# A change to a kernel

A Trainium2 kernel in raw Bass. Each change is traced through the code before it is run; then its result is given, and at the end why.

## The inputs

From the reference program:

~~~python
D_MODEL = 1024
BATCH = 1
SEQ = 1024
DEPTH = 1
DEC_BATCH = 8
DEC_SEQ = 4
PAST_LEN = 2048
PAGE_SIZE = 128
H_A = 8
DH_A = 64
W_A = H_A * DH_A
Q_BLOCK = 128
H_B = 8
DH_B = 64
W_B = H_B * DH_B
DECAY_LORA = 64
AAA_LORA = 64
GATE_LORA = 128
GN_EPS = 64e-5
N_GROUPS = 4
EXPERTS_PER_GROUP = 8
N_EXPERTS = N_GROUPS * EXPERTS_PER_GROUP
TOP_K_IN_GROUP = 2
D_EXPERT = 256
ROUTE_BLOCK = 256
NORM_EPS = 1e-6
FOX_COLS = 3 * W_A + H_A
RW_COLS = 3 * W_B + DECAY_LORA + AAA_LORA + GATE_LORA
GATE_COLS = 2 * D_MODEL
IN_COLS = FOX_COLS + RW_COLS + GATE_COLS
FOX_SPLITS = (W_A, 2 * W_A, 3 * W_A)
RW_SPLITS = (W_B, 2 * W_B, 3 * W_B, 3 * W_B + DECAY_LORA, 3 * W_B + DECAY_LORA + AAA_LORA)
kernel_name = "fox_rwkv7_hier_moe_step"
~~~

The reference program's inputs, by name, type and shape:

~~~text
x_prompt: float32 [1, 1024, 1024]
x_sample: float32 [8, 4, 1024]
cache_k: float32 [1, 160, 128, 8, 64]
cache_v: float32 [1, 160, 128, 8, 64]
cache_logf: float32 [1, 160, 128, 8]
page_table: int32 [8, 16]
state_wkv: float32 [1, 8, 8, 64, 64]
state_shift: float32 [1, 8, 1792]
norm_mix: float32 [1, 1024]
w_in: float32 [1, 1024, 5384]
b_f: float32 [1, 8]
mu_rw: float32 [1, 1792]
w0: float32 [1, 512]
w2: float32 [1, 64, 512]
a0: float32 [1, 512]
a2: float32 [1, 64, 512]
g2: float32 [1, 128, 512]
k_k: float32 [1, 512]
k_a: float32 [1, 512]
r_k: float32 [1, 8, 64]
lnx_w: float32 [1, 512]
lnx_b: float32 [1, 512]
p_a: float32 [1, 512, 1024]
p_b: float32 [1, 512, 1024]
w_o: float32 [1, 1024, 1024]
norm_ffn: float32 [1, 1024]
w_grp: float32 [1, 1024, 4]
w_exp: float32 [1, 1024, 32]
we_gate: float32 [1, 32, 1024, 256]
we_up: float32 [1, 32, 1024, 256]
we_down: float32 [1, 32, 256, 1024]
norm_final: float32 [1024]
~~~

## The kernel

This version passes the check below. Parts that the changes do not touch are left out, as marked.

~~~python
from contextlib import ExitStack, contextmanager
from itertools import accumulate
import numpy as np
import concourse.bass as bass
from concourse import mybir
P = 128
D = 1024
KD = D // P
SEQ, NB, TS = 1024, 8, 4
NS = NB * TS
NT = SEQ + NS
TT = SEQ // P
NTT = TT + 1
H, DH, W = 8, 64, 512
HP = H // 2
PAST, PAGE = 2048, 128
# ... lines 17 to 19 left out
EARLY = 2
RW = 3 * W + 64 + 64 + 128
FOX = 3 * W + H
# ... lines 23 to 39 stand in the diff
F32, BF16, I32 = mybir.dt.float32, mybir.dt.bfloat16, mybir.dt.int32
ALU, ACT = mybir.AluOpType, mybir.ActivationFunctionType
X = mybir.AxisListType.X
ds = bass.ds
VEC_FIELDS = [("norm_mix", 8), ("norm_ffn", 8), ("mu", 14), ("w0", 4), ("a0", 4), ("k_k", 4), ("k_a", 4),
              ("r_k", 4), ("lnx_w", 4), ("lnx_b", 4), ("b_f", 1)]
VEC_AT, _n = {}, 0
for _name, _k in VEC_FIELDS:
# ... lines 48 to 54 stand in the diff
    head = np.arange(P) // DH
    out["head_ones"] = (head[:, None] == head[None, :]).astype(np.float32)
# ... lines 57 to 70 stand in the diff
    out["own_past"] = np.concatenate([np.where(o, 0.0, NEG) for o in own], 1).astype(np.float32)
    q, tok = np.arange(P) % NS, np.arange(NS)[None, :]
    same = q[:, None] // TS == tok // TS
    out["seq_upper"] = (same & (q[:, None] < tok)).astype(np.float32)
    out["seq_upper_diag"] = (same & (q[:, None] <= tok)).astype(np.float32)
# ... lines 76 to 92 left out
class Steps:
    def __init__(self, sem):
        self.sem, self.n = sem, 0
    def done(self, ins):
# ... lines 97 to 100 left out
    def then(self, eng, ins):
        self.done(ins)
        self.settle(eng)
def build(nc, a, upto=99):
    with ExitStack() as ctx:
# ... lines 106 to 108 left out
        def sem(name):
            if name not in e.sems:
                e.sems[name] = nc.alloc_semaphore(name=name)
            return e.sems[name]
        e.sem = sem
        e.sb = lambda name, shape, dt=F32: ctx.enter_context(nc.sbuf_tensor(name, shape, dt))
        e.steps = {n: Steps(ctx.enter_context(nc.semaphore(f"{n}_steps"))) for n in ("dve", "act", "pool", "pe")}
# ... lines 116 to 120 left out
        e.ones = e.sb("ones", [P, SEQ])
# ... lines 122 to 124 left out
        e.c_rows = nc.dram_tensor("c_rows", (H, SEQ), F32, kind="Internal").ap()
        dram = lambda name, shape, dt=F32: nc.dram_tensor(name, shape, dt, kind="Internal").ap()
        e.CAP = NT
        e.table_d = dram("expert_table", (NE * e.CAP, 4), I32)
# ... lines 129 to 134 stand in the diff
        e.oaT = rows[:, KD * NT:].rearrange("p (k n) -> p k n", k=HP)
        e.x1 = rows[:, 0:NTT * D].rearrange("p (t d) -> p t d", t=NTT)
        e.beside_x1 = rows[:, NTT * D:]
        for n, stage in enumerate(STAGES):
            if n <= upto:
                stage(e)
            if len(e.sems) > 100:
                nc.clear_and_free_semaphores(list(e.sems.values()))
# ... lines 143 to 145 left out
def memory(e):
    with ExitStack() as ctx:
        sb = lambda name, shape, dt=F32: ctx.enter_context(e.nc.sbuf_tensor(name, shape, dt))
        ps = lambda name, shape, dt=F32: ctx.enter_context(e.nc.psum_tensor(name, shape, dt))
# ... lines 150 to 160 left out
BG = 4
CHUNKS = NPG // 2
SLOTS = [x for _g in range(NB // BG) for x in ([("keys", _g, _n) for _n in range(CHUNKS)] + [("first", _g, 0)]
                                              + [("values", _g, _n) for _n in range(CHUNKS)])]
def stage_fox(e):
    nc, a, sem = e.nc, e.a, e.sem
    N3 = NT // 3
    st = e.steps["dve"]
    UNITS_A = [(p, t) for p in range(HP) for t in TILE_ORDER]
    NU = len(UNITS_A)
    vec_loaded, const_loaded, table_loaded = sem("vec_loaded"), sem("const_loaded"), sem("table_loaded")
    x_loaded = [sem(f"x_loaded{k}") for k in range(KD)]
    w_loaded = [sem(f"qk_w_loaded{b}") for b in range(4)]
# ... lines 174 to 178 left out
    made, qk_act, qk_dve = sem("qk_made"), sem("qk_act"), sem("qk_dve")
# ... lines 180 to 197 left out
    with memory(e) as (sb, ps), nc.Block() as block:
# ... lines 199 to 211 left out
        spare = v_tok[:].rearrange("p t n -> p (t n)")
# ... lines 213 to 233 left out
        half = lambda s: slice(64 * s, 64 * s + 64)
# ... lines 235 to 262 left out
        def _(sp):
# ... lines 264 to 277 left out
            def load_page(i):
# ... lines 279 to 281 left out
                src = (a["cache_kT"][ds(n, 1)].squeeze(0) if is_key(i)
# ... lines 283 to 324 left out
        def _(pool):
            pages_of = lambda cache: cache.rearrange("n p h d -> (n p) (h d)") if len(cache.shape) == 4 else cache.rearrange("n p x -> (n p) x")
            rows = a["cache_v"].shape[0] * PAGE
# ... lines 328 to 357 left out
            for x in range(len(SLOTS)):
                kind, g, n = SLOTS[x]
# ... lines 360 to 364 left out
        def _(pe):
# ... lines 366 to 665 left out
        def _(dve):
# ... lines 667 to 680 left out
            dve.tensor_copy(e.identb[:], e.c("ident"))
# ... lines 682 to 702 left out
            for j in range(2, 2 * HP):
                dve.wait_ge(made, j + 1)
                dve.tensor_copy(qk[:, j, 2 * N3:NT], sets[j % 2][:, 2, 0:N3]).then_inc(qk_dve, 1)
                if j == HP:
                    dve.wait_ge(qs_zero, 1)
                    dve.wait_ge(qk_dve, HP)
                    for s in range(2):
                        for p in range(HP):
                            col = (2 * p + s) * TS
# ... lines 712 to 759 left out
            def normalise(u, s):
                n, mine = (UNITS_A[u][1] + 1) * P, stat[:, u % 2, s]
                dve.wait_ge(exped, 2 * u + s + 1)
                st.then(dve, dve.reciprocal(mine[:, 2:3], mine[:, 1:2]))
                dve.tensor_scalar(prob[:, u % 2, s, 0:n], prob[:, u % 2, s, 0:n], mine[:, 2:3], None,
                                  ALU.mult).then_inc(weighed, 1)
# ... lines 766 to 779 left out
            def keep_out(g, y):
                dve.wait_ge(d_turned, 2 * g + y + 1)
                for s in range(2):
                    for j in range(2):
# ... lines 784 to 786 left out
                        ins = dve.tensor_copy(e.oaT[half(s), p, at:at + BG * TS].rearrange("p (b t) -> p b t", b=BG),
# ... lines 788 to 820 left out
            def slot(x):
                kind, g, n = SLOTS[x]
# ... lines 823 to 848 left out
def stage_rwkv_front(e):
    nc, a, sem = e.nc, e.a, e.sem
# ... lines 851 to 856 left out
    e.alpha, e.beta = e.rw[:, 14:18], e.rw[:, 18:22]
    e.rho, e.gamma, e.val = e.u[:, 0:4], e.u[:, 4:8], e.u[:, 8:12]
    e.chunk_decay = rw("chunk_decay", [P, HP, NCH])
    w_loaded = [sem(f"rw_w_loaded{b}") for b in range(2)]
    made, kept = sem("rw_made"), sem("rw_kept")
    loaded, shifted, stored = sem("lora_loaded"), sem("rw_shifted"), sem("shift_stored")
    last_kept = sem("shift_kept")
    tanh_done, sg, sa, gl_done = sem("rw_tanh"), sem("rw_sig_z"), sem("rw_sig_a"), sem("rw_sig_g")
    made_z, made_a, sq_done, made_s = sem("rw_made_z"), sem("rw_made_a"), sem("rw_sq"), sem("rw_made_s")
# ... lines 866 to 874 stand in the diff
        w = sb("rw_w", [P, 2, KD, P])
        lora = sb("lora_w", [P, W])
        old = sb("shift_old", [P, 14, NB])
        last = sb("shift_last", [P, 14, NB + 1])
        t0, t2, t3, t4 = (sb(f"rw_t{n}", [P, NT]) for n in (0, 2, 3, 4))
        t1s = [sb(f"rw_t1_{b}", [P, NT]) for b in range(2)]
        keep = sb("keep", [P, NT], BF16)
        pp = [ps(f"rw_pp{b}", [P, 2, 512]) for b in range(2)]
# ... lines 883 to 888 stand in the diff
            sp.dma_start(w[:, 1], a["w_in"][8 + ORDER[1]]).then_inc(w_loaded[1], 16)
# ... lines 890 to 908 stand in the diff
                if u >= 2:
                    pe.wait_ge(kept, u - 1)
# ... lines 911 to 917 left out
                mm.then_inc(made, 1)
                if u in at_z:
                    p = at_z[u]
                    if p:
                        pe.wait_ge(sum_kept, p)
# ... lines 923 to 925 left out
                    quarter_products(lora[0:64, p * P:(p + 1) * P], e.u[0:64, 12]).then_inc(made_z, 1)
# ... lines 927 to 930 left out
                if u in at_s:
# ... lines 932 to 934 left out
                    quarter_products(e.c("head_ones"), t2[:]).then_inc(made_s, 1)
                if u in at_b:
                    p = at_b[u]
# ... lines 938 to 943 stand in the diff
                n, half = divmod(u, 2)
                act.wait_ge(made, u + 1)
                act.copy(e.u[:, ORDER[n], half * HN:(half + 1) * HN].rearrange("p (c n) -> p c n", c=2),
                         pp[u % 2][:, :, 0:QN]).then_inc(kept, 1)
# ... lines 948 to 950 left out
                if u in at_z:
# ... lines 952 to 954 left out
                    act.wait_ge(made_z, p + 1)
                    act.activation(quarters(t0[:]), banks, ACT.Sigmoid, bias=e.v("w0")[:, p:p + 1]).then_inc(sg, 1)
                if u in at_a:
                    p = at_a[u]
                    if p >= 2:
                        act.wait_ge(pair_done, p - 1)
                    act.wait_ge(made_a, p + 1)
                    act.activation(quarters(t1s[p % 2][:]), banks, ACT.Sigmoid, bias=e.v("a0")[:, p:p + 1]).then_inc(sa, 1)
# ... lines 963 to 965 left out
                    if p:
                        act.wait_ge(pair_done, p)
                    act.wait_ge(shifted, 3 + 2 * p)
                    act.activation(t2[:], e.gamma[:, p], ACT.Square, scale=e.v("k_k")[:, p:p + 1]).then_inc(sq_done, 1)
                if u in at_s:
                    p = at_s[u]
                    act.wait_ge(ss_max, p + 1)
                    act.activation(t2[:], t2[:], ACT.Sqrt).then_inc(rt, 1)
                if u - 2 in at_s:
# ... lines 975 to 977 left out
                    act.activation(t2[:], t3[:], ACT.Exp, scale=-1.0).then_inc(exps, 1)
                    act.activation(t1[:], t1[:], ACT.Exp)
                    act.wait_ge(exps, 2 * p + 1)
                    act.activation(t3[:], t3[:], ACT.Exp).then_inc(exps, 1)
                if u in at_b:
# ... lines 983 to 988 stand in the diff
            st.done(dve.memset(keep[:, 0:SEQ:C], 0.0))
            st.then(dve, dve.memset(keep[:, SEQ:NT:TS], 0.0))
# ... lines 991 to 1007 left out
            spare = e.alpha[:, HP - 1], e.beta[:, HP - 1]
# ... lines 1009 to 1012 left out
            for p in range(HP):
# ... lines 1014 to 1029 left out
                if p:
                    dve.wait_ge(made_b, p)
                dve.scalar_tensor_tensor(t4[:], r, e.v("r_k")[:, p:p + 1], k, ALU.mult, ALU.mult).then_inc(rk_ready, 1)
                dve.tensor_tensor(t1[:, m], t3[:, m], t0[:, m], ALU.subtract).then_inc(cum_ready, 1)
# ... lines 1034 to 1037 left out
                dve.tensor_tensor(k[:, m], k[:, m], t2[:, m], ALU.mult)
                dve.wait_ge(exps, 2 * p + 2)
                dve.tensor_tensor(e.alpha[:, p, m], e.alpha[:, p, m], t1[:, m], ALU.mult)
                dve.tensor_copy(e.chunk_decay[:, p], t3[:, C - 1:SEQ:C])
                dve.tensor_copy(e.sample_decay[:, p], t3[:, SEQ + TS - 1:NT:TS])
# ... lines 1043 to 1076 stand in the diff
        yp, zb = ps("scan_yp", [P, 512]), ps("scan_zb", [P, 512])
        xp, op = ps("scan_xp", [P, 2, HP, C]), ps("scan_op", [P, 2, HP, C])
# ... lines 1079 to 1097 stand in the diff
                j, third = divmod(x, 3)
                row, r = (j if kind == "gate" else 2 * KD + j), n % GATE_RING
                sp.dma_start(e.gate_d[row, :, third * GATE_N:(third + 1) * GATE_N], gate[:, r]).then_inc(gate_stored[r], 16)
                if kind == "gate" and third == 2 and j + 2 < 2 * KD:
                    sp.dma_start(gw[:, j % 2], a["w_in"][24 + j]).then_inc(w_loaded[j % 2], 16)
            sp.wait_ge(q["state_ready"], NCH + 1)
# ... lines 1104 to 1114 stand in the diff
            def units():
                for n, (kind, x) in enumerate(UNITS):
                    after(pe, q["unit_kept"], n - 1)
                    out = gp[n % 2]
                    j, third = divmod(x, 3)
                    at = slice(third * GATE_N, (third + 1) * GATE_N)
                    if kind == "gain":
# ... lines 1122 to 1132 stand in the diff
                        if k == KD - 1:
                            mm.then_inc(q["unit_made"], 1)
                        yield
            steps = units()
            def fill(count):
                for _ in range(count):
                    next(steps, None)
            def each(out, lhsT, rhs, start=True, stop=True):
                for p, hs in heads:
                    mm = pe.matmul(out(p, hs), lhsT(p, hs), rhs(p, hs), start=start, stop=stop)
                return mm
# ... lines 1144 to 1153 stand in the diff
                each(lambda p, hs: flat(g2[hs, p]), lambda p, hs: e.gamma[hs, p, at],
                     lambda p, hs: e.rw[hs, p:p + 15:14, at]).then_inc(q["made_g2"], 1)
# ... lines 1156 to 1176 stand in the diff
                pe.wait_ge(q["kept_g2"], 2 * c + 2)
                pe.wait_ge(q["state_ready"], c + 1)
                for p, hs in heads:
                    pe.matmul(xp[hs, 0, p], e.alpha[hs, p, at], state[hs, p], start=True, stop=False)
                    mm = pe.matmul(xp[hs, 0, p], mt[hs, b, p], vtok[hs, b, p], start=False, stop=True)
# ... lines 1182 to 1188 stand in the diff
                at = slice(c * C, c * C + C)
# ... lines 1190 to 1195 stand in the diff
                mm.then_inc(q["made_s"], 1)
                for p, hs in heads:
                    pe.matmul(op[hs, 0, p], e.rho[hs, p, at], state[hs, p], start=True, stop=False)
                    pe.matmul(op[hs, 0, p], rbt[hs, b, p], un[hs, p], start=False, stop=False)
                    mm = pe.matmul(op[hs, 0, p], rgt[hs, b, p], vtok[hs, b, p], start=False, stop=True)
                mm.then_inc(q["made_o"], 1)
            def turn(c):
                pe.wait_ge(q["gn_out"], c + 1)
                each(lambda p, hs: op[hs, 1, p], lambda p, hs: sqr[hs, p], lambda p, hs: ident[hs, hs]).then_inc(q["o_turned"], 1)
# ... lines 1205 to 1257 stand in the diff
                    after(act, gate_stored[n % GATE_RING], 16 * (n // GATE_RING))
                    act.copy(gate[:, n % GATE_RING], gp[n % 2][:, 0:GATE_N]).then_inc(q["unit_kept"], 1)
                    kept += 1
# ... lines 1261 to 1338 stand in the diff
                dve.reduce_sum(stat[:, 0], op[:, 0], X).then_inc(q["gn_sum"], 1)
                dve.wait_ge(q["gn_sum"], c + 1)
                dve.scalar_tensor_tensor(cent[:], stat[:, 0].unsqueeze(2).to_broadcast([P, HP, C]), -1.0 / DH, op[:, 0],
                                         ALU.mult, ALU.add).then_inc(q["gn_cent"], 1)
                dve.wait_ge(q["gn_cent"], c + 1)
                dve.tensor_tensor(sqr[:], cent[:], cent[:], ALU.mult).then_inc(q["gn_sq"], 1)
                dve.wait_ge(q["gn_sq"], c + 1)
                dve.reduce_sum(stat[:, 1], sqr[:], X).then_inc(q["gn_var"], 1)
            def normalise(c):
                dve.wait_ge(q["gn_root"], c + 1)
                dve.reciprocal(stat[:, 3], stat[:, 2]).then_inc(q["gn_rec"], 1)
                dve.wait_ge(q["gn_rec"], c + 1)
                dve.tensor_tensor(sqr[:], cent[:], stat[:, 3].unsqueeze(2).to_broadcast([P, HP, C]),
                                  ALU.mult).then_inc(q["gn_out"], 1)
            def add_gained(c):
                at = slice(c * C, c * C + C)
                dve.wait_ge(q["o_turned"], c + 1)
                for p in range(HP):
# ... lines 1357 to 1385 stand in the diff
    e.rw_mem.close()
    e.count = e.sb("count", [1, NE + 1], I32)
# ... lines 1388 to 1396 left out
    made, gated, summed, used = sem("mix_made"), sem("mix_gated"), sem("mix_summed"), sem("mix_used")
# ... lines 1398 to 1401 left out
    x_made, xo_kept, x_kept, x_turned, u_ready, l_made = (sem("rs_x_made"), sem("rs_xo_kept"), sem("rs_x_kept"), sem("rs_x_turned"), sem("rs_u_ready"),
# ... lines 1403 to 1407 left out
    NBK, HN = 4, SEQ // 2
    with memory(e) as (sb, ps), nc.Block() as block:
        wa, wb = sb("mix_wa", [P, 2, HP, P]), sb("mix_wb", [P, KD, HP, P])
        gate = sb("mix_gate", [P, 2, NT])
        gain = sb("rs_gain", [P, HP, NT])
        part = sb("mix_part", [P, 2, HN])
        empty = sb("empty", [P, NE * e.CAP // P * 4], I32)
        spare = e.xnT.rearrange("p k n -> p (k n)")
# ... lines 1416 to 1419 left out
        xs, cur, uv, bg = (by_token(x) for x in range(4))
# ... lines 1421 to 1424 left out
        ba, bb, bc = (ps(f"rs_{n}", [P, 512]) for n in ("grams", "xo", "tok"))
# ... lines 1426 to 1435 left out
        def _(sp):
# ... lines 1437 to 1459 left out
        def _(pool):
            pool.memset(empty[:], 1 << 24).then_inc(table_zero, 1)
        @block.tensor
        def _(pe):
            def product(n, weights, src):
# ... lines 1465 to 1474 left out
            ident = e.c("ident")
# ... lines 1476 to 1503 left out
            def lower(i):
                pe.wait_ge(u_ready, 2 * i + 2)
                src = cur if i else xs
# ... lines 1507 to 1514 left out
            def grow(p):
# ... lines 1516 to 1552 left out
        def _(act):
# ... lines 1554 to 1561 left out
        def _(dve):
            def keep_grams():
                mask = lambda name: e.c(name).unsqueeze(1).to_broadcast([P, HP, NS])
# ... lines 1565 to 1590 left out
            def mask_uv():
                dve.wait_ge(u_ready, 8)
                dve.wait_ge(tok_kept, 3)
                for p in range(HP):
                    ins = dve.tensor_tensor(uv_m[:, p], uv[:, p].unsqueeze(1).to_broadcast([P, NB, DH]),
# ... lines 1596 to 1608 left out
            def centre():
                dve.wait_ge(summed_heads, 1)
                st.then(dve, dve.scalar_tensor_tensor(flat(cent), sum_p, -1.0 / DH, flat(oT), ALU.mult, ALU.add))
                dve.tensor_tensor(sq, cent, cent, ALU.mult).then_inc(sq_in, 1)
# ... lines 1613 to 1683 left out
def stage_out_and_route(e):
    nc, a, sem = e.nc, e.a, e.sem
    st = e.steps["dve"]
    x_loaded = [sem(f"xr_loaded{b}") for b in range(3)]
    made, added, sq, std, rstd = sem("wo_made"), sem("x1_added"), sem("x1_sq"), sem("x1_std"), sem("x1_rstd")
# ... lines 1689 to 1694 left out
    kept = lambda name, shape: e.moe_w.enter_context(nc.sbuf_tensor(name, shape, F32))
# ... lines 1696 to 1699 left out
        spare = e.obT[:].rearrange("p h n -> p (h n)")
# ... lines 1701 to 1713 left out
        xp = [ps(f"x1_p{b}", [P, 2, 512]) for b in range(2)]
# ... lines 1715 to 1926 left out
def stage_moe(e):
    nc, a, sem = e.nc, e.a, e.sem
    NW, NG, TILES = 4, NE // 4, NE * R // P
# ... lines 1930 to 1933 left out
    ent_loaded, zero, turned, hT_act, hT_dve = (sem(f"moe_{n}") for n in ("ent_loaded", "zero", "turned", "hT_act", "hT_dve"))
    made_gu, silu, acted, a_turned, aT_ready = (sem(f"moe_{n}") for n in ("made_gu", "silu", "acted", "a_turned", "aT_ready"))
    made_y, y_act, y_dve = sem("moe_made_y"), sem("moe_y_act"), sem("moe_y_dve")
# ... lines 1937 to 1939 left out
        NL = NW - EARLY
# ... lines 1941 to 1951 left out
        hp, yp = ps("moe_hp", [P, 2, 512]), ps("moe_yp", [P, 2, 512])
        gu = [ps(f"moe_gu{b}", [P, 512]) for b in range(2)]
        ap = ps("moe_ap", [P, 512])
        half = KD // 2
        def after(eng, s, v):
            if v > 0:
                eng.wait_ge(s, v)
# ... lines 1959 to 2186 left out
    nc, a, sem = e.nc, e.a, e.sem
# ... lines 2188 to 2195 left out
        gain, junk = sb("gain", [P, D]), sb("f_junk", [P, D])
# ... lines 2197 to 2261 left out
        src = f[{"mu": "mu_rw"}.get(name, name)].reshape(-1)
        at = VEC_AT[name][0]
# ... lines 2264 to 2319 left out
~~~

## The check

Each version is built for the chip and then run in the instruction-level simulator with its race detector on. The run must end, and the outputs must be finite and agree with the reference within bounds. A version can fail by a data race, a semaphore race, a deadlock, NaN or inf, wrong values, a read of memory that it has not written, or a refusal by the build. The simulator fills memory that was never written with NaN and refuses most reads of bytes that still belong to an earlier tile.

## Change 1, to the kernel above

~~~diff
--- before.py
+++ after.py
@@ -23,17 +23,22 @@
 C = 64
 NCH = SEQ // C
 GATE_N, GATE_RING = NT // 3, 3
+SUB = 32
+HALF_CH = NCH // 2
+RING_T = 2
+SOLVE_STEPS = 6
 UNITS = []
-for _c in range(NCH):
-    if 6 <= _c < 12:
-        UNITS.append(("gain", 2 * (_c - 6)))
+for _c in range(1, NCH):
+    if 4 <= _c < 10:
+        UNITS.append(("gain", 2 * (_c - 4)))
     UNITS.append(("gate", 3 * _c))
-    if 6 <= _c < 12:
-        UNITS.append(("gain", 2 * (_c - 6) + 1))
+    if 4 <= _c < 10:
+        UNITS.append(("gain", 2 * (_c - 4) + 1))
     UNITS.extend([("gate", 3 * _c + 1), ("gate", 3 * _c + 2)])
-GAIN_STEPS = 3
-UNIT_STEPS = list(accumulate({"gate": KD, "gain": GAIN_STEPS}[_kind] for _kind, _ in UNITS))
-FILLS = ((0, 6, 0, 6, 2, 2, 1, 2, 1, 2, 1, 2, 1, 1), (3, 3, 3, 2, 2, 2, 1, 2, 1, 2, 2, 2, 1, 1))
+UNIT_STEPS = list(accumulate({"gate": KD, "gain": 1}[_kind] for _kind, _ in UNITS))
+FIRST_FILLS, FILLS, LAST_FILLS = (30, 34, 6), (7, 6, 6), (7, 4, 0)
+def fills_of(c):
+    return FIRST_FILLS if c == 0 else (FILLS if c < NCH else LAST_FILLS)
 NORM_EPS, GN_EPS = 1e-6, 64e-5
 NEG = -1.0e30
 EXP_HALF = float(np.exp(-0.5))
@@ -48,7 +53,6 @@
     VEC_AT[_name] = (_n, _n + _k)
     _n += _k
 NVEC = _n
-LEVELS = [1, 2, 4, 8, 16, 32]
 def shape_constants():
     out = {}
     out["ident"] = np.eye(P, dtype=np.float32)
@@ -57,14 +61,10 @@
     i, j = np.arange(P)[:, None], np.arange(P)[None, :]
     out["causal"] = np.where(j <= i, 0.0, NEG).astype(np.float32)
     t, s = (np.arange(P) % C)[:, None], np.arange(C)[None, :]
-    out["lower_eye"] = (t == s).astype(np.float32)
     out["upper"] = (t < s).astype(np.float32)
     out["upper_diag"] = (t <= s).astype(np.float32)
-    out["level0"] = -((t // 2 == s // 2) & (t % 2 == 1) & (s % 2 == 0)).astype(np.float32)
-    lv = [((s // (2 * z) == t // (2 * z)) & ((s // z) % 2 == 1) & ((t // z) % 2 == 0)).astype(np.float32)
-          for z in LEVELS]
-    lv[0] = -lv[0]
-    out["levels_t"] = np.concatenate(lv, 1)
+    out["minus_lower"] = -(s < t).astype(np.float32)
+    out["across"] = ((t < SUB) & (s >= SUB)).astype(np.float32)
     row, key = np.arange(P), np.arange(NS)
     own = [((row // NS)[:, None] + 4 * g == (key // TS)[None, :]) & ((row % TS)[:, None] >= (key % TS)[None, :])
            for g in range(2)]
@@ -129,6 +129,8 @@
         e.gate_d = dram("gate_rows", (2 * KD + HP, P, NT))
         e.xn_d = dram("xn_rows", (P, KD, NT))
         e.lf_d = dram("lf_rows", (H, NB * PAST))
+        e.l_d = dram("l_blocks", (2, 2, SUB, NCH, HP, SUB))
+        e.t_d = dram("t_blocks", (2, 2, 2, SUB, NCH, HP, SUB))
         e.h_d, e.y2_d = dram("h_rows", (NTT * P, D)), dram("y2", (2 * NT, D))
         rows = e.sb("rows", [P, (KD + HP) * NT])
         e.xnT = rows[:, 0:KD * NT].rearrange("p (k n) -> p k n", k=KD)
@@ -866,9 +868,12 @@
     ss_max, rt, exps, rk_ready, made_b, sum_kept = (sem("rw_ss_max"), sem("rw_root"), sem("rw_exps"),
                                                     sem("rw_rk"), sem("rw_made_b"), sem("rw_sum_kept"))
     cum_ready, pair_done = sem("rw_cum"), sem("rw_pair_done")
+    gate_kept, gate_stored = sem("rw_gate_kept"), sem("rw_gate_stored")
+    l_made, l_masked, l_stored = sem("rw_l_made"), sem("rw_l_masked"), sem("rw_l_stored")
     st = e.steps["dve"]
     ORDER = [12, 13] + [x for p in range(HP) for x in (HP + p, p)] + [2 * HP + p for p in range(HP)]
     NU, HN, QN = 2 * len(ORDER), NT // 2, NT // 4
+    GATES = 2
     BACK = (6, 7, 0, 1, 2, 3, 4, 5)
     at_z, at_a, at_s, at_b = ({u + 6 * p: p for p in range(HP)} for u in (4, 5, 6, 9))
     with memory(e) as (sb, ps), nc.Block() as block:
@@ -883,6 +888,9 @@
         qp = ps("rw_qp", [P, 4, 512])
         quarters = lambda x: x.rearrange("p (c n) -> p c n", c=4)
         banks = qp[:, :, 0:QN]
+        l_banks = [qp[:, x].rearrange("p (c h n) -> p c h n", c=2, h=HP) for x in range(4)]
+        l_stage = [x[:, 0:4 * HP * C].rearrange("p (c h n) -> p c h n", c=4, h=HP)
+                   for x in (t1s[0], t1s[1], t2, t4)]
         @block.sync
         def _(sp):
             sp.dma_start(w[:, 0], a["w_in"][8 + ORDER[0]]).then_inc(w_loaded[0], 16)
@@ -890,19 +898,52 @@
             sp.dma_start(old[:], a["shiftT"]).then_inc(loaded, 16)
             sp.dma_start(lora[0:64, :], a["w2"]).then_inc(loaded, 16)
             sp.dma_start(lora[64:P, :], a["a2"]).then_inc(loaded, 16)
-            for n in range(2, len(ORDER)):
+            for n in range(2, len(ORDER) + 1):
                 sp.wait_ge(made, 2 * (n - 1))
-                sp.dma_start(w[:, n % 2], a["w_in"][8 + ORDER[n]]).then_inc(w_loaded[n % 2], 16)
+                sp.dma_start(w[:, n % 2], a["w_in"][8 + ORDER[n] if n < len(ORDER) else 22]).then_inc(w_loaded[n % 2], 16)
+            def store_l(k):
+                sp.wait_ge(l_masked, 2 * k + 2)
+                for x in range(2):
+                    for b in range(2):
+                        at = slice(64 * x + SUB * b, 64 * x + SUB * b + SUB)
+                        sp.dma_start(e.l_d[x, b, :, 4 * k:4 * k + 4].rearrange("i c h j -> i (c h) j"),
+                                     l_stage[k][at].rearrange("p c h n -> p (c h) n")[:, :, SUB * b:SUB * b + SUB]
+                                     ).then_inc(l_stored, 16)
+            def store_gate(h):
+                sp.wait_ge(gate_kept, h + 1)
+                sp.dma_start(e.gate_d[0, :, h * HN:(h + 1) * HN], t3[:, h * HN:(h + 1) * HN]).then_inc(gate_stored, 16)
+            store_gate(0)
+            store_l(0)
+            store_l(1)
+            store_gate(1)
+            store_l(2)
+            store_l(3)
             sp.wait_ge(last_kept, len(ORDER))
             sp.dma_start(a["shift_out"], last[:]).then_inc(stored, 16)
             sp.wait_ge(stored, 16)
+            sp.wait_ge(gate_stored, 16 * GATES)
+            sp.wait_ge(l_stored, 16 * 16)
         @block.tensor
         def _(pe):
             def quarter_products(weights, source):
                 for c in range(4):
                     mm = pe.matmul(qp[:, c, 0:QN], weights, source[:, c * QN:(c + 1) * QN], start=True, stop=True)
                 return mm
-            for u in range(NU):
+            def lower_grams(g):
+                pe.wait_ge(pair_done, HP)
+                if g:
+                    pe.wait_ge(l_masked, 4 * g)
+                else:
+                    pe.wait_ge(sum_kept, HP)
+                for y in range(HALF_CH):
+                    at = slice((g * HALF_CH + y) * C, (g * HALF_CH + y + 1) * C)
+                    for p in range(HP):
+                        for s in range(2):
+                            hs = slice(64 * s, 64 * s + 64)
+                            mm = pe.matmul(l_banks[y // 2][hs, y % 2, p], e.alpha[hs, p, at], e.beta[hs, p, at],
+                                           start=True, stop=True)
+                mm.then_inc(l_made, 1)
+            for u in range(NU + GATES):
                 n, half = divmod(u, 2)
                 if half == 0:
                     pe.wait_ge(w_loaded[n % 2], 16 * (n // 2 + 1))
@@ -938,6 +979,8 @@
                     pe.wait_ge(ss_max, p + 1)
                     pe.wait_ge(rk_ready, p + 1)
                     quarter_products(e.c("head_ones"), t4[:]).then_inc(made_b, 1)
+                if u >= NU:
+                    lower_grams(u - NU)
         @block.scalar
         def _(act):
             for u in range(NU):
@@ -983,6 +1026,12 @@
                     p = at_b[u]
                     act.wait_ge(made_b, p + 1)
                     act.copy(quarters(e.obT[:, p]), banks).then_inc(sum_kept, 1)
+            act.wait_ge(pair_done, HP)
+            for h in range(GATES):
+                u = NU + h
+                act.wait_ge(made, u + 1)
+                act.copy(t3[:, h * HN:(h + 1) * HN].rearrange("p (c n) -> p c n", c=2),
+                         pp[u % 2][:, :, 0:QN]).then_inc(gate_kept, 1)
         @block.vector
         def _(dve):
             st.then(dve, dve.memset(keep[:], 1.0))
@@ -1043,34 +1092,52 @@
                 dve.tensor_tensor(r[:, m], r[:, m], t3[:, m], ALU.mult).then_inc(pair_done, 1)
             dve.wait_ge(pair_done, HP)
             dve.wait_ge(made_a, HP)
-            for p in range(HP):
+            def value(p):
                 shift(10 + p, (e.u[:, 12], t0[:])[p % 2])
                 dve.wait_ge(shifted, 11 + p)
                 dve.wait_ge(sum_kept, p + 1)
                 dve.tensor_tensor(e.obT[:, p], e.obT[:, p], e.val[:, p], ALU.mult)
+            def mask_lower(g):
+                mask = e.c("minus_lower").unsqueeze(1).to_broadcast([P, 2 * HP, C])
+                dve.wait_ge(l_made, g + 1)
+                if g:
+                    dve.wait_ge(made_b, HP)
+                for x in range(4):
+                    to = l_stage[2 * g + x // 2][:, x % 2 * 2:x % 2 * 2 + 2].rearrange("p c h n -> p (c h) n")
+                    dve.tensor_tensor(to, l_banks[x].rearrange("p c h n -> p (c h) n"), mask, ALU.mult).then_inc(l_masked, 1)
+            value(0)
+            value(1)
+            mask_lower(0)
+            value(2)
+            value(3)
+            mask_lower(1)
 def stage_rwkv_scan(e):
     nc, a, sem = e.nc, e.a, e.sem
     stored = sem("scan_stored")
-    names = ("made_g kept_g1 l_masked lt_ready t_ready masked made_g2 kept_g2 made_tok kept_tok kept_v made_y kept_y made_z "
+    names = ("made_g kept_g1 masked made_g2 kept_g2 made_tok kept_tok kept_v made_y kept_y made_z "
              "t_upd made_x kept_x made_u kept_u made_s made_o state_add state_ready gn_sum gn_cent gn_sq gn_var "
              "gn_root gn_rec gn_out o_turned o_stored unit_made unit_kept").split()
     q = {n: sem(f"scan_{n}") for n in names}
     w_loaded = [sem(f"gate_w_loaded{b}") for b in range(2)]
     gate_stored = [sem(f"gate_stored{s}") for s in range(GATE_RING)]
     g2_loaded = sem("scan_g2_loaded")
-    NL = len(LEVELS) - 1
+    ring_zero, blocks_loaded, solved, blocks_stored = (sem("ring_zero"), sem("blocks_loaded"), sem("blocks_solved"),
+                                                       sem("blocks_stored"))
+    turned, turned_stored = sem("blocks_turned"), sem("turned_stored")
+    t_loaded = [sem(f"t_loaded{r}") for r in range(RING_T)]
     with memory(e) as (sb, ps), nc.Block() as block:
         two = lambda name: sb(name, [P, 2, HP, C])
         rbt, mt, rgt = two("rbt"), two("mt"), two("rgt")
         btok, gtok, vtok = two("btok"), two("gtok"), two("vtok")
         tt = two("tt")
-        lt, ltm = sb("lt", [P, HP, C]), sb("ltm", [P, NL, HP, C])
-        tl, ys = sb("tl", [P, HP, C]), sb("ys", [P, HP, C])
-        xs, un = sb("xs", [P, HP, C]), sb("un", [P, HP, C])
+        ltm, ys, un = sb("ltm", [P, HP, C]), sb("ys", [P, HP, C]), sb("un", [P, HP, C])
         state, grown = sb("state_t", [P, HP, C]), sb("state_grown", [P, HP, C])
         cent, sqr = sb("gn_cent_t", [P, HP, C]), sb("gn_sqr", [P, HP, C])
         stat = sb("gn_stat", [P, 4, HP])
         gw = sb("gate_w", [P, 2, KD, P])
+        ring = sb("t_ring", [P, RING_T, 2, HP, C])
+        blocks, spare = sb("t_blocks_sb", [P, SUB, SUB]), sb("t_spare", [P, SUB // 2, SUB])
+        xs = e.ones[:, P:P + HP * C].rearrange("p (h n) -> p h n", h=HP)
         g2w = e.ones[:, W:2 * W]
         gate = e.u[:, 12, 0:GATE_RING * GATE_N].rearrange("p (s n) -> p s n", s=GATE_RING)
         b1, b2 = ps("scan_b1", [P, 512]), ps("scan_b2", [P, 512])
@@ -1079,19 +1146,21 @@
         gp = [ps(f"gate_p{b}", [P, 512]) for b in range(2)]
         pair_of = lambda bank: bank[:].rearrange("p (h x n) -> p h x n", h=HP, x=2)
         halves = lambda bank: bank[:].rearrange("p (x h n) -> p x h n", x=2, h=HP)
-        g1, g2, zp = pair_of(b1), pair_of(b2), pair_of(zb)
-        tk, lv = halves(b1), halves(zb)
+        g1, g2 = pair_of(b1), pair_of(b2)
+        tk = halves(b1)
+        yt, vt = halves(yp)[:, 0], halves(yp)[:, 1]
+        zt = halves(zb)[:, 0]
         heads = [(p, slice(64 * s, 64 * s + 64)) for p in range(HP) for s in range(2)]
         bc = lambda x: x.unsqueeze(1).to_broadcast([P, HP, C])
         flat = lambda x: x.rearrange("p a n -> p (a n)")
-        ypv = yp[:, 0:HP * C].rearrange("p (h n) -> p h n", h=HP)
+        t_rows, t_cols = (lambda c: ring[:, c % RING_T, 0]), (lambda c: ring[:, c % RING_T, 1])
         def after(eng, s, v):
             if v > 0:
                 eng.wait_ge(s, v)
         @block.sync
         def _(sp):
-            for j in range(2):
-                sp.dma_start(gw[:, j], a["w_in"][22 + j]).then_inc(w_loaded[j], 16)
+            for j in range(1, 3):
+                sp.dma_start(gw[:, j % 2], a["w_in"][22 + j]).then_inc(w_loaded[j % 2], 16)
             sp.dma_start(g2w, a["g2"]).then_inc(g2_loaded, 16)
             for n, (kind, x) in enumerate(UNITS):
                 sp.wait_ge(q["unit_kept"], n + 1)
@@ -1104,11 +1173,49 @@
             sp.dma_start(a["wkv_prompt"], state[:]).then_inc(stored, 16)
             sp.wait_ge(stored, 16)
             for s in range(GATE_RING):
-                sp.wait_ge(gate_stored[s], 16 * ((len(UNITS)) // GATE_RING))
+                sp.wait_ge(gate_stored[s], 16 * ((len(UNITS) + GATE_RING - 1 - s) // GATE_RING))
         @block.gpsimd
         def _(pool):
+            quarters = [(x, b, slice(32 * (2 * x + b), 32 * (2 * x + b) + 32)) for x in range(2) for b in range(2)]
+            def load_blocks(g):
+                if g:
+                    pool.wait_ge(blocks_stored, 64 * g)
+                    pool.wait_ge(turned, 2 * g)
+                for x, b, at in quarters:
+                    src = e.l_d[x, b, :, g * HALF_CH:(g + 1) * HALF_CH].rearrange("i c h j -> (c h) i j")
+                    pool.dma_start(blocks[at], src).then_inc(blocks_loaded, 16)
+            def store_blocks(g):
+                to = lambda kind, x, b: e.t_d[kind, x, b, :, g * HALF_CH:(g + 1) * HALF_CH].rearrange("i c h j -> (c h) i j")
+                pool.wait_ge(solved, g + 1)
+                for x, b, at in quarters:
+                    pool.dma_start(to(0, x, b), blocks[at]).then_inc(blocks_stored, 16)
+                for y in range(2):
+                    pool.wait_ge(turned, 2 * g + y + 1)
+                    for x, b, at in quarters:
+                        pool.dma_start(to(1, x, b)[:, y * SUB // 2:(y + 1) * SUB // 2], spare[at]).then_inc(turned_stored, 16)
+            def load_ring(c):
+                r, g = c % RING_T, c // HALF_CH
+                pool.wait_ge(blocks_stored, 64 * (g + 1))
+                pool.wait_ge(turned_stored, 128 * (g + 1))
+                if c >= RING_T:
+                    pool.wait_ge(q["t_upd"], c - RING_T + 1)
+                else:
+                    pool.wait_ge(ring_zero, 1)
+                for kind in range(2):
+                    for x, b, _ in quarters:
+                        at, col = slice(64 * x + SUB * b, 64 * x + SUB * b + SUB), slice(SUB * b, SUB * b + SUB)
+                        pool.dma_start(ring[at, r, kind, :, col], e.t_d[kind, x, b, :, c]).then_inc(t_loaded[r], 16)
+            load_blocks(0)
+            pool.memset(ring[:], 0.0).then_inc(ring_zero, 1)
             pool.tensor_copy(e.sample[:, 0:12], e.rw[:, 0:12, SEQ:NT])
             pool.tensor_copy(e.sample[:, 14:22], e.rw[:, 14:22, SEQ:NT])
+            store_blocks(0)
+            for c in range(NCH):
+                if c == RING_T:
+                    load_blocks(1)
+                if c == HALF_CH:
+                    store_blocks(1)
+                load_ring(c)
         @block.tensor
         def _(pe):
             ident = e.c("ident")
@@ -1122,11 +1229,10 @@
                         pe.wait_ge(g2_loaded, 16)
                         pe.matmul(out[:, 0:GATE_N], g2w[:, j * P:(j + 1) * P], e.u[:, 13, at], start=True,
                                   stop=True).then_inc(q["unit_made"], 1)
-                        for _ in range(GAIN_STEPS):
-                            yield
+                        yield
                         continue
                     if third == 0:
-                        pe.wait_ge(w_loaded[j % 2], 16 * (j // 2 + 1))
+                        pe.wait_ge(w_loaded[j % 2], 16 * ((j + 1) // 2))
                     for k in range(KD):
                         mm = pe.matmul(out[:, 0:GATE_N], gw[:, j % 2, k, :], e.xnT[:, k, at],
                                        start=(k == 0), stop=(k == KD - 1))
@@ -1144,10 +1250,9 @@
             def grams(c):
                 at = slice(c * C, c * C + C)
                 after(pe, q["kept_tok"], 2 * c)
-                after(pe, q["t_upd"], NL * c)
+                after(pe, q["kept_v"], c)
                 each(lambda p, hs: flat(g1[hs, p]), lambda p, hs: e.beta[hs, p, at], lambda p, hs: e.rw[hs, p:p + 15:14, at])
-                each(lambda p, hs: lv[hs, 0, p], lambda p, hs: e.alpha[hs, p, at], lambda p, hs: e.beta[hs, p, at])
-                each(lambda p, hs: lv[hs, 1, p], lambda p, hs: e.val[hs, p, at], lambda p, hs: ident[hs, hs]).then_inc(q["made_g"], 1)
+                each(lambda p, hs: vt[hs, p], lambda p, hs: e.val[hs, p, at], lambda p, hs: ident[hs, hs]).then_inc(q["made_g"], 1)
             def grams2(c):
                 at = slice(c * C, c * C + C)
                 after(pe, q["kept_g2"], 2 * c)
@@ -1156,21 +1261,20 @@
             def tokens(c):
                 at = slice(c * C, c * C + C)
                 pe.wait_ge(q["kept_g1"], c + 1)
+                pe.wait_ge(q["masked"], c + 1)
                 each(lambda p, hs: tk[hs, 0, p], lambda p, hs: e.beta[hs, p, at], lambda p, hs: ident[hs, hs])
                 each(lambda p, hs: tk[hs, 1, p], lambda p, hs: e.gamma[hs, p, at], lambda p, hs: ident[hs, hs]).then_inc(q["made_tok"], 1)
-            def level_y(c, l):
-                if l == 0:
-                    pe.wait_ge(q["t_ready"], 2 * c + 2)
-                    pe.wait_ge(q["masked"], c + 1)
-                after(pe, q["t_upd"], c * NL + l)
-                each(lambda p, hs: ypv[hs, p], lambda p, hs: ltm[hs, l, p], lambda p, hs: tl[hs, p]).then_inc(q["made_y"], 1)
-            def level_z(c, b, l):
-                if l == 0:
-                    pe.wait_ge(q["kept_v"], c + 1)
-                pe.wait_ge(q["kept_y"], c * NL + l + 1)
-                if l < NL - 1:
-                    each(lambda p, hs: zp[hs, p, 0], lambda p, hs: tt[hs, b, p], lambda p, hs: ys[hs, p])
-                each(lambda p, hs: zp[hs, p, 1], lambda p, hs: ys[hs, p], lambda p, hs: tt[hs, b, p]).then_inc(q["made_z"], 1)
+            def across(c):
+                pe.wait_ge(t_loaded[c % RING_T], 128 * (c // RING_T + 1))
+                pe.wait_ge(q["masked"], c + 1)
+                after(pe, q["kept_y"], c)
+                rows = t_rows(c)
+                each(lambda p, hs: yt[hs, p], lambda p, hs: ltm[hs, p], lambda p, hs: rows[hs, p]).then_inc(q["made_y"], 1)
+            def corner(c):
+                pe.wait_ge(q["kept_y"], c + 1)
+                after(pe, q["t_upd"], c)
+                cols = t_cols(c)
+                each(lambda p, hs: zt[hs, p], lambda p, hs: ys[hs, p], lambda p, hs: cols[hs, p]).then_inc(q["made_z"], 1)
             def x(c, b):
                 at = slice(c * C, c * C + C)
                 pe.wait_ge(q["kept_v"], c + 1)
@@ -1182,7 +1286,7 @@
                 mm.then_inc(q["made_x"], 1)
             def u(c, b):
                 pe.wait_ge(q["kept_x"], c + 1)
-                pe.wait_ge(q["t_upd"], NL * (c + 1))
+                pe.wait_ge(q["t_upd"], c + 1)
                 after(pe, q["o_stored"], c)
                 each(lambda p, hs: op[hs, 1, p], lambda p, hs: tt[hs, b, p], lambda p, hs: xs[hs, p]).then_inc(q["made_u"], 1)
             def s_and_o(c, b):
@@ -1190,6 +1294,7 @@
                 pe.wait_ge(q["kept_u"], c + 1)
                 pe.wait_ge(q["kept_tok"], 2 * c + 2)
                 pe.wait_ge(q["kept_g1"], c + 1)
+                after(pe, q["gn_cent"], c)
                 for p, hs in heads:
                     pe.matmul(xp[hs, 1, p], btok[hs, b, p], un[hs, p], start=True, stop=False)
                     mm = pe.matmul(xp[hs, 1, p], gtok[hs, b, p], vtok[hs, b, p], start=False, stop=True)
@@ -1205,53 +1310,34 @@
             for c in range(NCH + 1):
                 b, m, d = c % 2, c - 1, 1 - c % 2
                 A, B = c < NCH, c > 0
-                f = FILLS[min(c, 1)]
+                f = fills_of(c)
                 if B:
                     x(m, d)
-                    fill(f[0])
                 if A:
                     grams(c)
-                    fill(f[1])
+                fill(f[0])
                 if B:
                     u(m, d)
-                    fill(f[2] if A else 0)
                 if A:
                     grams2(c)
-                    fill(f[3])
+                fill(f[1])
                 if B:
                     s_and_o(m, d)
                 if A:
                     tokens(c)
-                    fill(f[4])
-                    level_y(c, 0)
-                    fill(f[5])
-                    level_z(c, b, 0)
-                    fill(f[6])
-                    level_y(c, 1)
-                    fill(f[7])
-                    level_z(c, b, 1)
-                    fill(f[8])
-                    level_y(c, 2)
-                    fill(f[9])
-                    level_z(c, b, 2)
-                    fill(f[10])
+                    across(c)
+                fill(f[2])
+                if A:
+                    corner(c)
                 if B:
                     turn(m)
-                if A:
-                    level_y(c, 3)
-                    fill(f[11])
-                    level_z(c, b, 3)
-                    fill(f[12])
-                    level_y(c, 4)
-                    fill(f[13])
-                    level_z(c, b, 4)
             fill(UNIT_STEPS[-1])
         @block.scalar
         def _(act):
             kept = 0
             def keep_units(c, point):
                 nonlocal kept
-                done = sum(FILLS[min(x, 1)][y] for x in range(c) for y in range(14)) + sum(FILLS[min(c, 1)][:point + 1])
+                done = sum(sum(fills_of(x)) for x in range(c)) + sum(fills_of(c)[:point + 1])
                 while kept < len(UNITS) and UNIT_STEPS[kept] <= done:
                     n = kept
                     act.wait_ge(q["unit_made"], n + 1)
@@ -1261,78 +1347,72 @@
             for c in range(NCH + 1):
                 b, m = c % 2, c - 1
                 A, B = c < NCH, c > 0
-                def keep_y(l):
-                    act.wait_ge(q["made_y"], c * NL + l + 1)
-                    act.copy(ys[:], ypv).then_inc(q["kept_y"], 1)
                 if B:
                     act.wait_ge(q["made_x"], m + 1)
-                    act.copy(xs[:], xp[:, 0]).then_inc(q["kept_x"], 1)
-                    keep_units(c, 0)
+                    act.copy(xs, xp[:, 0]).then_inc(q["kept_x"], 1)
                 if A:
                     act.wait_ge(q["made_g"], c + 1)
-                    act.wait_ge(q["l_masked"], c + 1)
-                    act.copy(vtok[:, b], lv[:, 1]).then_inc(q["kept_v"], 1)
-                    keep_units(c, 1)
+                    act.copy(vtok[:, b], vt).then_inc(q["kept_v"], 1)
+                keep_units(c, 0)
                 if B:
                     act.wait_ge(q["made_u"], m + 1)
                     act.mul(un[:], op[:, 1], -1.0).then_inc(q["kept_u"], 1)
+                keep_units(c, 1)
                 if A:
-                    keep_units(c, 3)
                     act.wait_ge(q["made_tok"], c + 1)
                     act.copy(btok[:, b], tk[:, 0]).then_inc(q["kept_tok"], 1)
                     act.copy(gtok[:, b], tk[:, 1]).then_inc(q["kept_tok"], 1)
-                    keep_y(0)
-                    keep_units(c, 5)
-                    keep_y(1)
-                    keep_units(c, 7)
+                    act.wait_ge(q["made_y"], c + 1)
+                    act.copy(ys[:], yt).then_inc(q["kept_y"], 1)
                 if B:
                     act.wait_ge(q["gn_var"], m + 1)
                     act.activation(stat[:, 2], stat[:, 1], ACT.Sqrt, scale=1.0 / DH, bias=e.eps[:, 1:2]).then_inc(q["gn_root"], 1)
-                if A:
-                    keep_y(2)
-                    keep_units(c, 9)
-                    keep_y(3)
-                    keep_units(c, 11)
-                    keep_y(4)
-                    keep_units(c, 13)
+                keep_units(c, 2)
             for n in range(kept, len(UNITS)):
                 act.wait_ge(q["unit_made"], n + 1)
                 after(act, gate_stored[n % GATE_RING], 16 * (n // GATE_RING))
                 act.copy(gate[:, n % GATE_RING], gp[n % 2][:, 0:GATE_N]).then_inc(q["unit_kept"], 1)
         @block.vector
         def _(dve):
+            st = e.steps["dve"]
             dve.memset(state[:], 0.0).then_inc(q["state_ready"], 1)
+            product = spare[:].rearrange("p i j -> p (i j)")
+            def solve(g):
+                dve.wait_ge(blocks_loaded, 64 * (g + 1))
+                if g:
+                    dve.wait_ge(turned_stored, 128 * g)
+                for j in range(1, SUB - 1):
+                    n = SUB - 1 - j
+                    grow = product[:, 0:n * j].rearrange("p (i c) -> p i c", i=n)
+                    st.then(dve, dve.tensor_tensor(grow, blocks[:, j + 1:, j:j + 1].to_broadcast([P, n, j]),
+                                                   blocks[:, j:j + 1, 0:j].to_broadcast([P, n, j]), ALU.mult))
+                    st.then(dve, dve.tensor_tensor(blocks[:, j + 1:, 0:j], blocks[:, j + 1:, 0:j], grow, ALU.add))
+                    yield
+                dve.memset(blocks[:].rearrange("p i j -> p (i j)")[:, 0:SUB * SUB:SUB + 1], 1.0).then_inc(solved, 1)
+                dve.wait_ge(solved, g + 1)
+                for y in range(2):
+                    if y:
+                        dve.wait_ge(turned_stored, 128 * g + 64)
+                    half = blocks[:, :, y * SUB // 2:(y + 1) * SUB // 2].rearrange("p i j -> p j i")
+                    dve.tensor_copy(spare[:], half).then_inc(turned, 1)
+                    yield
             def prepare(c, b):
-                lv_t = e.c("levels_t")
                 dve.wait_ge(q["made_g"], c + 1)
-                dve.tensor_copy(lt[:], g1[:, :, 1, :]).then_inc(q["lt_ready"], 1)
-                dve.tensor_tensor(tl[:], lv[:, 0], bc(e.c("level0")), ALU.mult).then_inc(q["l_masked"], 1)
-                dve.wait_ge(q["lt_ready"], 2 * c + 1)
-                dve.tensor_tensor(tt[:, b], lt[:], bc(lv_t[:, 0:C]), ALU.mult).then_inc(q["lt_ready"], 1)
-                dve.wait_ge(q["l_masked"], c + 1)
-                dve.tensor_tensor(tl[:], tl[:], bc(e.c("lower_eye")), ALU.add).then_inc(q["t_ready"], 1)
-                dve.wait_ge(q["lt_ready"], 2 * c + 2)
-                dve.tensor_tensor(tt[:, b], tt[:, b], bc(e.c("lower_eye")), ALU.add).then_inc(q["t_ready"], 1)
+                dve.tensor_tensor(ltm[:], g1[:, :, 1, :], bc(e.c("across")), ALU.mult).then_inc(q["masked"], 1)
                 dve.tensor_tensor(rbt[:, b], g1[:, :, 0, :], bc(e.c("upper_diag")), ALU.mult).then_inc(q["kept_g1"], 1)
-                for l in range(NL):
-                    ins = dve.tensor_tensor(ltm[:, l], lt[:], bc(lv_t[:, (l + 1) * C:(l + 2) * C]), ALU.mult)
-                ins.then_inc(q["masked"], 1)
             def prepare2(c, b):
                 dve.wait_ge(q["made_g2"], c + 1)
                 dve.tensor_tensor(mt[:, b], g2[:, :, 1, :], bc(e.c("upper")), ALU.mult).then_inc(q["kept_g2"], 1)
                 dve.tensor_tensor(rgt[:, b], g2[:, :, 0, :], bc(e.c("upper_diag")), ALU.mult).then_inc(q["kept_g2"], 1)
-            def update(c, b, l):
-                n = c * NL + l
-                dve.wait_ge(q["made_z"], n + 1)
-                dve.wait_ge(q["t_ready"], 2 * c + 2)
-                after(dve, q["t_upd"], n)
-                if l < NL - 1:
-                    dve.tensor_tensor(tl[:], tl[:], zp[:, :, 0, :], ALU.subtract)
-                dve.tensor_tensor(tt[:, b], tt[:, b], zp[:, :, 1, :], ALU.subtract).then_inc(q["t_upd"], 1)
+            def update(c, b):
+                dve.wait_ge(q["made_z"], c + 1)
+                dve.wait_ge(t_loaded[c % RING_T], 128 * (c // RING_T + 1))
+                dve.tensor_tensor(tt[:, b], t_cols(c), zt, ALU.subtract).then_inc(q["t_upd"], 1)
             def new_state(c):
-                dve.wait_ge(q["made_o"], c + 1)
+                dve.wait_ge(q["made_s"], c + 1)
                 dve.tensor_tensor(grown[:], state[:], xp[:, 1], ALU.add).then_inc(q["state_add"], 1)
                 dve.wait_ge(q["state_add"], c + 1)
+                dve.wait_ge(q["made_o"], c + 1)
                 dve.tensor_tensor(state[:], grown[:], e.chunk_decay[:, :, c:c + 1].to_broadcast([P, HP, C]),
                                   ALU.mult).then_inc(q["state_ready"], 1)
             def centre(c):
@@ -1357,29 +1437,26 @@
                     ins = dve.scalar_tensor_tensor(e.obT[:, p, at], op[:, 1, p], e.v("lnx_w")[:, p:p + 1], e.obT[:, p, at],
                                                    ALU.mult, ALU.add)
                 ins.then_inc(q["o_stored"], 1)
+            for _ in solve(0):
+                pass
+            later = solve(1)
             for c in range(NCH + 1):
                 b, m = c % 2, c - 1
                 A, B = c < NCH, c > 0
                 if A:
                     prepare(c, b)
+                    prepare2(c, b)
                 if B:
                     new_state(m)
+                    centre(m)
+                    normalise(m)
+                if RING_T < c <= HALF_CH:
+                    for _ in range(SOLVE_STEPS):
+                        next(later, None)
                 if A:
-                    prepare2(c, b)
-                    update(c, b, 0)
-                if B:
-                    centre(m)
-                if A:
-                    update(c, b, 1)
-                if B:
-                    normalise(m)
-                if A:
-                    update(c, b, 2)
-                    update(c, b, 3)
+                    update(c, b)
                 if B:
                     add_gained(m)
-                if A:
-                    update(c, b, 4)
 def stage_mix(e):
     nc, a, sem = e.nc, e.a, e.sem
     st = e.steps["dve"]
~~~

### Trace

1. Hunks in order.
   - Constants: `SUB`, `HALF_CH`=8, `RING_T`=2, `SOLVE_STEPS`=6; `UNITS` starts at chunk 1; gain units take 1 step; there are three fill tuples.
   - Shape constants: `lower_eye`, `level0` and `levels_t` go; `minus_lower` and `across` come.
   - DRAM: `l_d` and `t_d` are added.
   - Front: two gate units (u=28, 29), `lower_grams` into `qp`, masking into `t1s`, `t2`, `t4`, stores to `l_d`, a gate copy into `t3`.
   - Scan setup: `ring`, `blocks`, `spare`; `xs` moves into `e.ones`; `vt` and `yt` share bank `yp`; new semaphores.
   - Pool: block loads and stores, ring loads.
   - PE: `across` and `corner` replace five levels.
   - ACT: reordered, one `kept_y` per chunk.
   - DVE: `solve` generator, one `update` per chunk, new loop order.

2. Front weights. `ORDER` has 2+8+4=14 entries, so NU=28. Load n=14 waits `made` 26 and fills slot 0 with `w_in[22]`. Unit 28 waits 16*(14//2+1)=128, and slot 0 receives loads n=0,2,...,14, which is 8*16=128. For `pp`, u=28 waits `kept` 27 and u=29 waits 28; ACT reaches 28. Closed.

3. Front grams. `lower_grams(0)` waits `pair_done` 4 and `sum_kept` 4, so `qp` has been drained. `lower_grams(1)` waits `l_masked` 4. Each bank holds 2*4*64=512 fp32, exactly 2 KiB. A stage tile takes 1024 of NT=1056 columns. `store_l(k)` waits 2k+2, and k=0..3 match `l_stage[2*g + x//2]`. There are 16 stores, giving 256, and SP waits 16*16. `t4` is protected by `made_b` HP. `shift` is left out, so its scratch use cannot be checked.

4. Is the cross-queue order in the front cyclic? SP stores gate 0 first and needs `gate_kept` 1; ACT needs `pair_done` 4 and `made` 29; PE issues unit 28 before `lower_grams(0)`. DVE's `value(0)`, `value(1)` need only `sum_kept` 2. No cycle is printed.

5. Solve arithmetic. With N=-L, step j adds N[i,j]*T[j,0:j] to rows j+1 and up. Column j is still untouched at step j, because step j changes only columns 0..j-1. The range is j=1..30; at j=30, n=1. The largest product is 15*16=240, within 512. The diagonal slice 0:1024:33 names 32 elements. The algebra closes. Partitions: (c h)=8*4=32 per quarter, four quarters, 128.

6. Solve group 0. `load_blocks(0)` raises `blocks_loaded` to 64. DVE runs all of `solve(0)`, and sets `solved` 1 and `turned` 1. Pool stores the rows (`blocks_stored` 64), then half 0 (`turned_stored` 64); DVE's y=1 wait of 64 passes, then `turned` 2 leads to `turned_stored` 128. `load_ring(0)` and `load_ring(1)` follow, each adding 2*4*16=128 to its slot's semaphore. Closed.

7. Bank `yp`. At c=0, could `across(0)` write `yt` while ACT still reads `vt`? `across` has no `kept_v` wait. However `fill(30)` before it reaches unit 2, whose `after(pe, q["unit_kept"], n - 1)` waits for 1, and ACT keeps unit 0 only in `keep_units(0, 0)`, after the `vtok` copy. The Trainium skill's vector/PSUM pages describe ScalarE's queue as strict FIFO. For c>0, `s_and_o(m)` waits `kept_u`, which ACT raises after `kept_v`. `grams(c)` follows `corner(c-1)`, which waits `kept_y` c. Closed by these lines.

8. Other banks. `b1`: `tokens` waits `kept_g1` and `masked`. `zb`: `corner` waits `t_upd` c. `xp`: `x` waits `state_ready`. `op`: `u` waits `o_stored`, and `made_o` precedes `centre`. No unordered pair is found.

9. Gate units. There are 45 gate units (360 steps) plus 12 gain units, 57 in all. Weights: j=1 waits 16 on slot 1, j=2 waits 16 on slot 0, j=3 waits 32 on slot 1. The final store waits are (59-s)//3=19 each. Closed.

10. Generator trips for `solve(1)`. DVE runs
    `if RING_T < c <= HALF_CH:` with six `next` calls, so c=3..8.
    Through c=7 that is 5*6=30 calls. The j loop has exactly 30 yields (j=1..30). After call 30 the generator stands at the yield following j=30. The memset with `.then_inc(solved, 1)` is emitted by call 31, which falls at c=8. Hence `solved` reaches 2 only inside DVE's c=8 trip, after `prepare`, `prepare2`, `new_state(7)`, `centre(7)`, `normalise(7)`.

11. Who needs `solved` 2? Pool reaches c=8: `if c == HALF_CH: store_blocks(1)`, with `pool.wait_ge(solved, g + 1)` = 2, then `load_ring(8)`. Before that, slot 0 had chunks 0,2,4,6, so `t_loaded[0]` = 512.

12. PE at c=8. `x(7)`, `grams(8)`, `u(7)`, `grams2(8)`, `s_and_o(7)`, `tokens(8)`, then `across(8)` waits `t_loaded[0]` at 128*(8//2+1)=640. It needs `load_ring(8)`, so `made_y` stays at 8.

13. ACT at c=8. After the `kept_tok` copies come `act.wait_ge(q["made_y"], c + 1)`, which is 9, then `kept_y`, and only then `act.wait_ge(q["gn_var"], m + 1)` and the Sqrt that raises `gn_root` to 8. Earlier trips raised it for m=0..6, to 7.

14. DVE at c=8. Could it pass `normalise(7)` regardless? That begins `dve.wait_ge(q["gn_root"], c + 1)` with c=7, so 8. The value is 7, and no other printed instruction raises it. DVE therefore stops before call 31.
    The ring is: DVE waits `gn_root` 8; ACT waits `made_y` 9 before giving it; PE waits `t_loaded[0]` 640 before giving that; Pool waits `solved` 2; DVE gives `solved` 2 only after its wait on `gn_root`. Every member is an in-order instruction stream, so no timing escapes it.

15. Can an earlier trip avoid or pre-empt this? At c=3..7, `across(c)` needs only group 0 blocks, and `load_ring(c)` waits `t_upd` c-1, raised by `update(c-2)`; these pass. `load_blocks(1)` waits `blocks_stored` 64 and `turned` 2, both met. So the run reaches c=8.

16. Space. Scan tiles change from `lt`+`ltm`+`tl`+`ys`+`xs`+`un` = 10 KiB to 3+4+4+2 = 13 KiB, while constants drop by 2048-512=1536 bytes. Growth is about 1.5 KiB; the total cannot be formed. `xs` occupies `e.ones` columns 128..383, clear of `g2w` at 512; later users of those columns are left out.

17. Weighing. The front, the solve algebra, the banks and the ring counts close. The cycle in steps 10 to 14 is certain on every schedule: six steps per chunk leave `solve(1)` exactly short of its `solved` increment when chunk 8 begins, and the ACT order puts `gn_root` behind `made_y`. Hidden space or `e.ones` use is only possible. The forecast is a deadlock at chunk 8 of the scan.

Verdict before the run: it deadlocks (chance of passing: 4 in 100).

### Result

The version deadlocked.

~~~text
DeadlockException: Deadlock detected!
simulate(): machine quiescent with 12 timeline(s) still parked — deadlock:
  Core 0: DVE waits for ACT, ACT waits for PE, PE waits for PL, PL waits for DVE.
  The program has branches, so an instruction said to be still to come may never run.
  Core 0: DVE is stuck at I-11259 (Reciprocal, kernel.py:1429): scan_gn_root (Sem162) is 7 and must be >= 8. ACT I-10612 (Activation, kernel.py:1369) would add 1, but comes 1 instruction after I-10610, where ACT is stuck; 8 more instructions would add to it.
  Core 0: ACT is stuck at I-10610 (TensorCopy, kernel.py:1366): scan_made_y (Sem146) is 8 and must be >= 9. PE I-9065 (Matmult, kernel.py:1248) would add 1, but comes 8 instructions after I-9057, where PE is stuck; 7 more instructions would add to it.
  Core 0: PE is stuck at I-9057 (EventSemaphore, just before ke
~~~

## Trying a fix

Steps 10 to 14 found it: DVE stuck at `scan_gn_root` 7 of 8, ACT at `scan_made_y` 8 of 9, with PE and Pool closing the ring; the message is cut in PE's line. `SOLVE_STEPS = 6` sets it off. Both final `turned` calls must precede trip 8.

~~~diff
--- before.py
+++ after.py
@@ -27,5 +27,5 @@
 HALF_CH = NCH // 2
 RING_T = 2
-SOLVE_STEPS = 6
+SOLVE_STEPS = 7
 UNITS = []
 for _c in range(1, NCH):
~~~

Trips 3 to 7 now make 35 calls: call 31 gives `solved` 2, and call 32 the last `turned`, all in trip 7. Call 32 waits `turned_stored` 192; Pool can supply it, since `load_ring(7)` needs only `t_upd` 6 and `load_ring(8)` 7. No tile or semaphore total changes. Later stages stayed hidden: left-out uses of the removed constants or of the `e.ones` columns under `xs` could fail, as could rounding bounds. Passing is likelier than not. Chance of passing: 77 in 100.

The patched version passed the check.

The pass confirms that the wait ring is gone and that no second fault shows in the check; the version was not run on a chip. The patch cures the fault. "Both final `turned` calls must precede trip 8" is too strong: they must precede trip 8's `gn_root` wait. It gives up some spreading of the solve: call 32's wait for Pool's half store now stands before `update(7)`. Trip 8's calls are idle, so `c <= HALF_CH` could become `c < HALF_CH`.

## Why change 1 failed

The rule comes from the code: an increment that chunk 8 needs must not stand behind a wait that can be met only after chunk 8 has received it. Before the change no wait of this kind existed, because each chunk's triangular solve was built from that chunk's own grams. A chip would hang too (not run): the Trainium skill's page on debugging hangs lists unsatisfiable semaphore waits as a cause.

The trace in hindsight. The forecast was right, by the right cause. Step 10 decided it with 30 yields against 30 calls, and steps 11 to 14 closed the ring. The run reached chunk 8, as step 15 held.

Step 4 is false in "need only `sum_kept` 2". `value` also waits for `shifted` 11 and 12, after `pair_done` and `made_a` HP.

Step 7 is false in "vector/PSUM pages describe ScalarE's queue". Of these two pages, the one that states the strict FIFO is the PSUM page, so the citation should leave out the vector page.

Step 3 left `shift`'s scratch use open and step 16 left later `e.ones` users and the space total open. The patched version's pass settles these for the check only.

To carry over. When a generator's work is spread over loop trips, count its yields against the calls and find the trip that emits its final increment. Then check that this increment does not sit behind a wait on the same engine that depends on its consumer.
